# A change to a kernel

A Trainium2 kernel in Tile for eight cores. Each change is traced through the code before it is run; then its result is given, and at the end why.

## The inputs

From the reference program:

~~~python
D_MODEL = 2048
BATCH = 1
SEQ = 512
DEPTH = 1
CONV_WIDTH = D_MODEL // 2
CONV_K = 3
HEAD_DIM = 128
ATTN_WIDTH = D_MODEL // 2
N_HEADS = ATTN_WIDTH // HEAD_DIM
D_FF = 4 * D_MODEL
BLOCK_Q = 128
EPS = 1e-6
SPLIT_SIZES = (CONV_WIDTH, CONV_WIDTH, CONV_WIDTH,
               ATTN_WIDTH, ATTN_WIDTH, ATTN_WIDTH,
               N_HEADS, D_MODEL, D_MODEL)
IN_COLS = sum(SPLIT_SIZES)
SPLIT_POINTS = tuple(int(v) for v in np.cumsum(SPLIT_SIZES)[:-1])
kernel_name = "hybrid_conv_fox_gated_block"
_drawn_inputs = setup_float32
def setup_float32(seed: int = 0) -> dict:
    key = jax.random.key(0)
    ks = jax.random.split(key, 14)
    nrm = jax.random.normal
    x = nrm(ks[0], (BATCH, SEQ, D_MODEL), jnp.float32)
    g_mix = 1.0 + 0.02 * nrm(ks[1], (DEPTH, D_MODEL), jnp.float32)
    w_in = nrm(ks[2], (DEPTH, D_MODEL, IN_COLS), jnp.float32) * D_MODEL ** -0.5
    b_f = 2.0 + 0.5 * nrm(ks[3], (DEPTH, N_HEADS), jnp.float32)
    b_gate = 0.02 * nrm(ks[4], (DEPTH, 2 * D_MODEL), jnp.float32)
    conv_w = nrm(ks[5], (DEPTH, CONV_K, CONV_WIDTH), jnp.float32) * CONV_K ** -0.5
    w_conv_out = nrm(ks[6], (DEPTH, CONV_WIDTH, D_MODEL), jnp.float32) * CONV_WIDTH ** -0.5
    w_attn_out = nrm(ks[7], (DEPTH, ATTN_WIDTH, D_MODEL), jnp.float32) * ATTN_WIDTH ** -0.5
    w_mix_out = nrm(ks[8], (DEPTH, D_MODEL, D_MODEL), jnp.float32) * D_MODEL ** -0.5
    g_mlp = 1.0 + 0.02 * nrm(ks[9], (DEPTH, D_MODEL), jnp.float32)
    w_ff1 = nrm(ks[10], (DEPTH, D_MODEL, D_FF), jnp.float32) * D_MODEL ** -0.5
    w_ff2 = nrm(ks[11], (DEPTH, D_FF, D_MODEL), jnp.float32) * D_FF ** -0.5
    g_final = 1.0 + 0.02 * nrm(ks[12], (D_MODEL,), jnp.float32)
    return {"x": x, "g_mix": g_mix, "w_in": w_in, "b_f": b_f, "b_gate": b_gate,
            "conv_w": conv_w, "w_conv_out": w_conv_out, "w_attn_out": w_attn_out,
            "w_mix_out": w_mix_out, "g_mlp": g_mlp, "w_ff1": w_ff1, "w_ff2": w_ff2,
            "g_final": g_final}
def setup_float32(seed=0):
    import zlib
    import numpy as np
    out = dict(_drawn_inputs(seed))
    spreads = {}
    factors = {'g_mix': 2.867, 'b_gate': 8.0, 'g_mlp': 11.716, 'g_final': 8.474}
    for name, (base, spread) in spreads.items():
        noise = np.random.default_rng([zlib.crc32(name.encode()), seed]).standard_normal(out[name].shape)
        drawn = base * np.exp(spread * noise) if base else spread * noise
        out[name] = __import__('jax').numpy.asarray(drawn.astype(out[name].dtype))
    for name, factor in factors.items():
        out[name] = (out[name] * factor).astype(out[name].dtype)
    return out
def setup_inputs():
    return {k: jnp.asarray(v).astype(jnp.bfloat16) for k, v in setup_float32(0).items()}
~~~

## The kernel

This version passes the check below.

~~~python
from contextlib import ExitStack
import concourse.bass as bass
from concourse import mybir
BF = mybir.dt.bfloat16
F32 = mybir.dt.float32
ACT = mybir.ActivationFunctionType
ALU = mybir.AluOpType
ET = mybir.EngineType
AX = mybir.AxisListType
C8 = ("core_a", "core_b", "hbm")
GROUPS = [list(range(8))]
D, S, KT = 2048, 512, 16
EPS = 1e-6
RD = D ** -0.5
NEG = -1e30
NLE = "natural_log_exp_and_others"
SYNC = mybir.DependencyInfo(mybir.DependencyClass.Sync, mybir.DependencyReason.DATA)
def input_shard_spec():
    return {
        "x": (None, C8, None),
        "b_f": (None, C8),
        "conv_w": (None, None, C8),
        "w_conv_out": (None, None, C8),
        "w_attn_out": (None, None, C8),
        "w_mix_out": (None, None, C8),
        "g_mlp": (None, C8),
        "w_ff1": (None, None, C8),
    }
def kernel(tc, ins, outs):
    nc = tc.nc
    out = outs[0]
    x = ins["x"][0]
    w_in = ins["w_in"][0].rearrange("(k p) c -> p k c", p=128)
    with (
        tc.sbuf_pool(name="const", bufs=1) as cp,
        tc.sbuf_pool(name="wts", bufs=1) as wp,
        tc.sbuf_pool(name="act", bufs=1) as ap,
        tc.sbuf_pool(name="tmp", bufs=3) as tp,
        tc.psum_pool(name="mm", bufs=1) as mmp,
        tc.psum_pool(name="att", bufs=4) as atp,
        tc.manual_schedule(engines={ET.PE, ET.Activation, ET.DVE, ET.SP}),
    ):
        banks = [mmp.tile([128, 512], F32, name=f"bank{i}") for i in range(4)]
        turn = iter(range(10**6))
        def bank():
            return banks[next(turn) % 4]
        def after(dma, ins):
            tc.add_manual_dep(dma.ins, ins.ins.name, SYNC, reason="load paced by compute")
        head = ap.tile([128, 4, 1024], BF, name="head", tag="gm0")
        xs = head[:, 0]
        vrow = cp.tile([16, 128], BF, name="vrow")
        vrow2 = cp.tile([9, 128], BF, name="vrow2")
        for i in range(2):
            cols = slice(256 * i, 256 * i + 256)
            nc.sync.dma_start(out=xs.rearrange("p (j c) -> p j c", j=2)[:, :, cols],
                              in_=x.rearrange("t (h j c) -> (t h) j c", h=2, j=2)[:, :, cols])
            if i == 0:
                nc.sync.dma_start(out=vrow[:], in_=ins["g_mix"][0].rearrange("(k p) -> k p", p=128))
        apid = nc.scalar.partition_id()
        pid = nc.sync.partition_id()
        def load_in(name, off, width, n, step=KT):
            t = wp.tile([128, KT, width], BF, name=name, tag="w8" if n == 256 else "w4", bufs=2 if n == 256 else 6)
            for k in range(0, KT, step):
                loads.append(nc.sync.dma_start(out=t[:, k:k + step, 0:n], in_=w_in[:, k:k + step, bass.ds(pid * n + off, n)]))
            return t
        loads = []
        wgc = wp.tile([128, KT, 256], BF, name="wgc", tag="w8", bufs=2)
        def load_gc(eng, pid, q):
            return eng.dma_start(out=wgc[:].rearrange("p (j q) c -> p j q c", q=4)[:, :, q, :],
                                 in_=w_in.rearrange("p (j q) c -> p j q c", q=4)[:, :, q, bass.ds(pid * 256 + 6152, 256)])
        for q in range(2):
            load_gc(nc.scalar, apid, q)
        nc.scalar.preload_act_table_set(NLE)
        bf_c = cp.tile([128, 1], BF, name="bf_c")
        gfin = cp.tile([128, 256], BF, name="gfin")
        xw = ap.tile([128, 2 * D], BF, name="xw", tag="gm1")[0:64, 0:D]
        idb = cp.tile([128, 128], BF, name="idb")
        nc.gpsimd.memset(idb[:], 0.0)
        nc.gpsimd.affine_select(out=idb[:], in_=idb[:], compare_op=ALU.not_equal, fill=1.0, base=0,
                                pattern=[[-1, 128]], channel_multiplier=1)
        idf = cp.tile([128, 128], F32, name="idf")
        onef = cp.tile([128, 128], F32, name="onef")
        upf = cp.tile([128, 128], F32, name="upf")
        bones = cp.tile([128, 128], BF, name="bones")
        pairs = cp.tile([128, 128], F32, name="pairs")
        zb = cp.tile([128, 512], BF, name="zb")
        epsc = cp.tile([128, 1], F32, name="epsc")
        nc.vector.memset(zb[:], 0.0)
        red2 = cp.tile([128, 64], F32, name="red2")
        nc.vector.tensor_reduce(out=red2[:], in_=idb[:].rearrange("p (t h) -> p t h", h=2), axis=AX.X, op=ALU.add)
        nc.vector.tensor_copy(pairs[:].rearrange("p (t h) -> p t h", h=2),
                              red2[:].unsqueeze(2).to_broadcast([128, 64, 2]))
        nc.vector.memset(epsc[:], EPS)
        nc.gpsimd.tensor_copy(idf[:], idb[:])
        nc.gpsimd.memset(onef[:], 1.0)
        nc.gpsimd.affine_select(out=upf[:], in_=onef[:], compare_op=ALU.is_ge, fill=0.0, base=0,
                                pattern=[[1, 128]], channel_multiplier=-1)
        def open_group(dsts):
            group = ExitStack()
            cc = group.enter_context(tc.collective(replica_groups=GROUPS, shared_outs=dsts, sems=len(dsts)))
            return group, cc, iter(cc.sems)
        def gather(grp, dst, src, pattern="R p f -> S p R f", **kw):
            _, cc, sems = grp
            s = next(sems)
            inc = cc.remote_dma_broadcast_einops(dst, src, remote_sem=s, repeat=pattern, **kw)
            cc.wait_inc(s, inc, acquire=[dst])
        def alltoall(grp, dst, src, pattern, sizes):
            _, cc, sems = grp
            s = next(sems)
            inc = cc.remote_dma_broadcast_einops(dst, src, remote_sem=s, rearrange=pattern, sizes=sizes)
            cc.wait_inc(s, inc, acquire=[dst])
        hT = ap.tile([128, 8, 8, 2, 64], BF, name="hT", tag="hx")
        ORDER = [0, 4, 1, 5, 2, 6, 3, 7]
        r1b = ap.tile([128, S], F32, name="r1b")
        r1s = ap.tile([128, S], F32, name="r1s")
        xo = ap.tile([64, 8, 256], BF, name="xo")
        g0 = open_group([*(hT[:, i] for i in range(8)), r1b[:], xo[:]])
        def rstd(o, ms):
            t = tp.tile([128, 1], F32, name="lnv", tag="lnv")
            nc.scalar.activation(out=t[:], in_=ms, func=ACT.Ln, bias=epsc[:])
            nc.scalar.activation(out=o, in_=t[:], func=ACT.Exp, scale=-0.5)
        vecs = cp.tile([128, 16], F32, name="vecs")
        ss1 = cp.tile([128, 1], F32, name="ss1")
        r1 = cp.tile([128, 1], F32, name="r1")
        def keep_busy(n, w=512):
            warm = bank()
            for _ in range(n):
                nc.tensor.matmul(warm[:, 0:w], lhsT=zb[:, 0:128], rhs=zb[:, 0:w], start=True, stop=True)
        keep_busy(5)
        vps = atp.tile([128, 16], BF, name="vps", tag="att")
        nc.tensor.transpose(vps[:], vrow[:], idb[0:16, 0:16])
        nc.vector.tensor_copy(vecs[:], vps[:])
        nc.scalar.activation(out=head[:, 1], in_=xs, func=ACT.Square, scale=RD, accum_out=ss1[:])
        evac = []
        for i, c in enumerate(ORDER):
            ps = atp.tile([128, 128], BF, name="ps", tag="att")
            nc.tensor.transpose(ps[:], xs[:, c * 128:(c + 1) * 128], idb[:])
            own = head[:, 2, i * 128:(i + 1) * 128].rearrange("p (h t) -> p h t", h=2)
            evac.append(nc.vector.tensor_tensor(
                out=own, in0=ps[:].rearrange("p (t h) -> p h t", h=2),
                in1=vecs[:].rearrange("p (h c) -> p h c", h=2)[:, :, c:c + 1].to_broadcast([128, 2, 64]), op=ALU.mult))
            gather(g0, hT[:, i], own, "R p h t -> S p R h t")
            keep_busy(1, 128)
        rps = atp.tile([128, 1], F32, name="rps", tag="att")
        nc.tensor.matmul(rps[:], lhsT=pairs[:], rhs=ss1[:], start=True, stop=True)
        keep_busy(1)
        rstd(r1[:], rps[:])
        red = cp.tile([128, 16], F32, name="red")
        nc.vector.tensor_reduce(out=red[:], in_=idf[:].rearrange("p (c t) -> p t c", c=8), axis=AX.X, op=ALU.add)
        nc.vector.tensor_copy(bones[:].rearrange("p (c t) -> p c t", c=8),
                              red[:].unsqueeze(1).to_broadcast([128, 8, 16]))
        for q in (2, 3):
            after(load_gc(nc.sync, pid, q), evac[2])
        wq = load_in("wq", 3072, 128, 128, 4)
        after(loads[0], evac[7])
        for h in range(2):
            nc.sync.dma_start(
                out=vrow2[5 + 2 * h:7 + 2 * h, :],
                in_=ins["b_gate"][0][bass.ds(pid * 256 + h * D, 256)].rearrange("(m p) -> m p", p=128))
        nc.sync.dma_start(out=vrow2[0:2, :], in_=ins["g_mlp"][0].rearrange("(k p) -> k p", p=128))
        nc.sync.dma_start(out=vrow2[2:5, :], in_=ins["conv_w"][0])
        with nc.allow_non_contiguous_dma(reason="small"):
            nc.sync.dma_start(out=bf_c[:], in_=ins["b_f"][:, :].to_broadcast([128, 1]))
        wk = load_in("wk", 4096, 128, 128, 8)
        wv = load_in("wv", 5120, 130, 128)
        with nc.allow_non_contiguous_dma(reason="one column"):
            nc.sync.dma_start(out=wv[:, :, 128:129], in_=w_in[:, :, bass.ds(pid + 6144, 1)])
        crow = cp.tile([128, 128], BF, name="crow")
        selb = cp.tile([128, 4, 128], BF, name="selb")
        parts = cp.tile([128, 4], F32, name="parts")
        nc.vector.memset(crow[:], 0.0)
        nc.vector.tensor_reduce(out=parts[:], in_=idf[:, 0:96].rearrange("p (s t) -> p t s", s=3)[:, 0:4, :], axis=AX.X, op=ALU.add)
        nc.vector.tensor_copy(selb[:], parts[:].unsqueeze(2).to_broadcast([128, 4, 128]))
        bff = cp.tile([128, 1], F32, name="bff")
        vec2 = cp.tile([128, 9], F32, name="vec2")
        gmf, convf, bgf = vec2[:, 0:2], vec2[:, 2:5], vec2[:, 5:9]
        def proj(w, lo, t0=0, n=512, hook=(-1, None)):
            ps = bank()
            for k in range(KT):
                if k == hook[0]:
                    hook[1]()
                i, j = ORDER.index(k % 8), k // 8
                last = nc.tensor.matmul(ps[:, 0:n], lhsT=w[:, k, lo:lo + 128],
                                        rhs=hT[:, i, t0 // 64:(t0 + n) // 64, j, :], start=(k == 0), stop=(k == KT - 1))
            return ps, last
        gates = ap.tile([128, 4, S], F32, name="gates", tag="gu")
        def gate_out(ps, g, t0, n):
            t = tp.tile([128, S], F32, name="gt", tag="gt", bufs=2)
            nc.vector.tensor_tensor(out=t[:, 0:n], in0=ps[:, 0:n], in1=r1b[:, t0:t0 + n], op=ALU.mult)
            nc.scalar.activation(out=gates[:, g, t0:t0 + n], in_=t[:, 0:n], func=ACT.Sigmoid, bias=bgf[:, g:g + 1])
        hs = [ap.tile([128, 4, 2, S], BF, name=f"hs{i}", tag="t8", bufs=2) for i in range(2)]
        early = [bank() for m in range(2)]
        for i, c in enumerate(ORDER):
            for m in range(2):
                for j in range(2):
                    nc.tensor.matmul(early[m][:], lhsT=wgc[:, 8 * j + c, m * 128:(m + 1) * 128], rhs=hT[:, i, :, j, :],
                                     start=(i + j == 0), stop=(i + j == 8))
            nc.vector.tensor_copy(hs[i // 4][:, i % 4].rearrange("p j (r t) -> p r j t", r=8), hT[:, i])
        dgr = cp.tile([128, 64], F32, name="dgr")
        nc.vector.tensor_scalar(out=dgr[:], in0=idf[:].rearrange("p (t h) -> p t h", h=2)[:, :, 0], scalar1=r1[:],
                                scalar2=None, op0=ALU.mult)
        rown = cp.tile([128, 64], F32, name="rown")
        def send_r1():
            rrow = atp.tile([128, 64], F32, name="rrow", tag="att")
            nc.tensor.matmul(rrow[:], lhsT=onef[:], rhs=dgr[:], start=True, stop=True)
            sent = nc.scalar.copy(out=rown[:], in_=rrow[:])
            gather(g0, r1b[:].rearrange("p (r t) -> p r t", r=8), rown[:], "R p t -> S p R t")
            after(nc.sync.dma_start(out=xw, in_=x), sent)
            alltoall(g0, xo[:], xw, "R t (S f) -> S t R f", dict(S=8, R=8))
            g0[0].close()
        qT = ap.tile([128, S], BF, name="qT")
        kT = ap.tile([128, S], BF, name="kT")
        pq, _ = proj(wq, 0)
        v2 = atp.tile([128, 9], BF, name="v2", tag="att")
        nc.tensor.transpose(v2[:], vrow2[:], idb[0:9, 0:9])
        nc.vector.tensor_copy(vec2[:], v2[:])
        nc.vector.tensor_copy(bff[:], bf_c[:])
        pk, _ = proj(wk, 0, hook=(4, send_r1))
        wcc = load_in("wcc", 1024, 128, 128)
        ra = tp.tile([128, 256], F32, name="ra", tag="s1", bufs=5)
        nc.vector.tensor_scalar(out=ra[0:4, 0:128], in0=r1b[0:4, 0:128], scalar1=idf[0:4, 0:1], scalar2=None, op0=ALU.mult)
        for b in range(1, 4):
            nc.vector.scalar_tensor_tensor(out=ra[0:4, 0:128], in0=r1b[0:4, b * 128:(b + 1) * 128], scalar=idf[0:4, b:b + 1],
                                           in1=ra[0:4, 0:128], op0=ALU.mult, op1=ALU.add)
        for m in range(2):
            gate_out(early[m], m, 0, 512)
        nc.scalar.preload_act_table_set(NLE)
        r1c = cp.tile([128, 4], F32, name="r1c")
        v = ap.tile([128, 4, 128], BF, name="v")
        fl = cp.tile([128, 4], F32, name="fl")
        def values(b, ps):
            for i, c in enumerate(ORDER):
                for j in range(2):
                    nc.tensor.matmul(ps[:, 0:129], lhsT=hs[i // 4][:, i % 4, j, b * 128:(b + 1) * 128],
                                     rhs=wv[:, 8 * j + c, 0:129], start=(i + j == 0), stop=(i + j == 8))
        def values_out(b, ps):
            nc.vector.tensor_scalar(out=fl[:, b:b + 1], in0=ps[:, 128:129], scalar1=r1c[:, b:b + 1], scalar2=bff[:],
                                    op0=ALU.mult, op1=ALU.add)
            nc.vector.tensor_scalar(out=v[:, b, :], in0=ps[:, 0:128], scalar1=r1c[:, b:b + 1], scalar2=None, op0=ALU.mult)
        pv = [atp.tile([128, 512], F32, name="pv", tag="att") for b in range(2)] + [bank() for b in range(2)]
        values(0, pv[0])
        values(1, pv[1])
        rcp = atp.tile([128, 4], F32, name="rcp", tag="att")
        nc.tensor.matmul(rcp[:], lhsT=ra[0:4, 0:128], rhs=idf[0:4, 0:4], start=True, stop=True)
        sent = nc.vector.tensor_copy(r1c[:], rcp[:])
        wcv = load_in("wcv", 2048, 128, 128)
        after(loads[-1], sent)
        wcb = load_in("wcb", 0, 128, 128)
        wga = load_in("wga", 8200, 256, 256)
        wbr = wp.tile([128, 32, 256], BF, name="wbr", tag="wbr")
        wco, wao, wmx = wbr[:, 0:8], wbr[:, 8:16], wbr[:, 16:32]
        nc.sync.dma_start(out=wco, in_=ins["w_conv_out"][0].rearrange("(k p) c -> p k c", p=128))
        nc.sync.dma_start(out=wao, in_=ins["w_attn_out"][0].rearrange("(k p) c -> p k c", p=128))
        nc.sync.dma_start(out=wmx, in_=ins["w_mix_out"][0].rearrange("(k p) c -> p k c", p=128))
        gown = cp.tile([128, 256], BF, name="gown")
        nc.sync.dma_start(out=gown[:], in_=ins["g_final"][bass.ds(pid * 256, 256)].unsqueeze(0).to_broadcast([128, 256]))
        wf1 = [wp.tile([128, 16, 256], BF, name=f"wf1_{a}", tag="f1", bufs=4) for a in range(4)]
        wf1s = ins["w_ff1"][0].rearrange("(k p) (a c) -> p a k c", p=128, a=4)
        def load_f1(i):
            a, k = i // 2, i % 2 * 8
            return nc.sync.dma_start(out=wf1[a][:, k:k + 8, :], in_=wf1s[:, a, k:k + 8, :])
        for i in range(3):
            load_f1(i)
        values_out(0, pv[0])
        values_out(1, pv[1])
        nc.vector.tensor_tensor(out=qT[:], in0=pq[:], in1=r1b[:], op=ALU.mult)
        values(2, pv[2])
        values_out(2, pv[2])
        values(3, pv[3])
        values_out(3, pv[3])
        ga_all = [ap.tile([128, 8, 512], BF, name=f"ga_all{h}", tag=f"gm{h}") for h in range(2)]
        mg_all = [ap.tile([128, 2, 8, 256], BF, name=f"mg_all{h}", tag="t8", bufs=2) for h in range(2)]
        mg = [ap.tile([128, 512], BF, name=f"mg{h}") for h in range(2)]
        h2 = [ap.tile([128, 512], BF, name=f"h2{h}") for h in range(2)]
        x2t = ap.tile([128, 4, 256], BF, name="x2t")
        x2r = ap.tile([128, 4, 256], BF, name="x2r")
        g1 = open_group([ga_all[0][:], ga_all[1][:]])
        nabs = cp.tile([128, 4], F32, name="nabs")
        nc.vector.scalar_tensor_tensor(out=nabs[:], in0=fl[:], scalar=-1.0, in1=fl[:], op0=ALU.mult, op1=ALU.min)
        nc.vector.tensor_tensor(out=kT[:], in0=pk[:], in1=r1b[:], op=ALU.mult)
        ef = cp.tile([128, 4], F32, name="ef")
        nc.scalar.activation(out=ef[:], in_=nabs[:], func=ACT.Exp)
        lf = cp.tile([128, 4], F32, name="lf")
        nc.scalar.activation(out=lf[:], in_=ef[:], func=ACT.Ln, bias=1.0)
        logf = cp.tile([128, 4], F32, name="logf")
        nc.vector.scalar_tensor_tensor(out=logf[:], in0=fl[:], scalar=0.0, in1=lf[:], op0=ALU.min, op1=ALU.subtract)
        pref = cp.tile([128, 4], F32, name="pref")
        nc.vector.memset(pref[:, 0:1], 0.0)
        for j in range(1, 4):
            nc.vector.tensor_tensor(out=pref[:, j:j + 1], in0=pref[:, j - 1:j], in1=logf[:, j - 1:j], op=ALU.add)
        nc.vector.tensor_tensor(out=r1s[:], in0=r1b[:], in1=r1b[:], op=ALU.mult)
        ca = [ap.tile([128, 2, 256], BF, name=f"ca{h}") for h in range(2)]
        ncb = ap.tile([128, S], F32, name="ncb")
        scale = float(128) ** -0.5
        def scores(bs):
            mid = []
            for b in bs:
                w = 128 * (b + 1)
                sp = atp.tile([128, 512], F32, name="sp", tag="att")
                nc.tensor.matmul(sp[:, 0:w], lhsT=qT[:, b * 128:(b + 1) * 128], rhs=kT[:, 0:w], start=True, stop=True)
                lg = tp.tile([128, 512], F32, name="lg", tag="lg", bufs=2)
                if b:
                    nc.vector.scalar_tensor_tensor(out=lg[:, 0:w - 128], in0=sp[:, 0:w - 128], scalar=scale, in1=ncb[:, 0:w - 128],
                                                   op0=ALU.mult, op1=ALU.add)
                nc.vector.scalar_tensor_tensor(out=lg[:, w - 128:w], in0=sp[:, w - 128:w], scalar=scale, in1=ncm[:, b, :],
                                               op0=ALU.mult, op1=ALU.add)
                nmx = tp.tile([128, 1], F32, name="nmx", tag="nmx")
                nc.vector.tensor_reduce(out=nmx[:], in_=lg[:, 0:w], axis=AX.X, op=ALU.max, negate=True)
                pe = tp.tile([128, 512], F32, name="pe", tag="pe", bufs=2)
                sm = tp.tile([128, 1], F32, name="sm", tag="sm")
                nc.scalar.activation(out=pe[:, 0:w], in_=lg[:, 0:w], func=ACT.Exp, bias=nmx[:], accum_out=sm[:])
                mid.append((w, pe, sm))
            out = []
            for w, pe, sm in mid:
                rs = tp.tile([128, 1], F32, name="rs", tag="rs")
                nc.vector.reciprocal(out=rs[:], in_=sm[:])
                pb = tp.tile([128, 512], BF, name="pb", tag="pb", bufs=2)
                nc.vector.tensor_scalar(out=pb[:, 0:w], in0=pe[:, 0:w], scalar1=rs[:], scalar2=None, op0=ALU.mult)
                out.append(pb)
            return out
        def weigh_t(b, pb):
            pt = atp.tile([128, 4, 128], BF, name="pt", tag="att")
            for j in range(b + 1):
                nc.tensor.transpose(pt[:, j, :], pb[:, j * 128:(j + 1) * 128], idb[:])
            pts = tp.tile([128, 4, 128], BF, name="pts", tag="pts", bufs=2)
            nc.vector.tensor_copy(pts[:, 0:b + 1, :], pt[:, 0:b + 1, :])
            return pts
        def weigh_v(b, pts):
            op = atp.tile([128, 512], F32, name="op", tag="att")
            for j in range(b + 1):
                last = nc.tensor.matmul(op[:, 0:128], lhsT=v[:, j, :], rhs=pts[:, j, :], start=(j == 0), stop=(j == b))
            nc.scalar.copy(out=ca[b // 2][:, 1, (b % 2) * 128:(b % 2 + 1) * 128], in_=op[:, 0:128])
            return last
        def running_sum():
            cps = atp.tile([128, 512], F32, name="cps", tag="att")
            nc.tensor.matmul(cps[0:4, 0:128], lhsT=logf[:], rhs=upf[:], start=True, stop=False)
            nc.tensor.matmul(cps[0:4, 0:128], lhsT=pref[:], rhs=onef[:], start=False, stop=True)
            rest = tp.tile([128, 2, 128], F32, name="rest", tag="lg", bufs=2)
            midp = tp.tile([128, 128], BF, name="midp", tag="pb", bufs=2)
            nc.vector.tensor_scalar(out=crow[0:4], in0=cps[0:4, 0:128], scalar1=-1.0, scalar2=None, op0=ALU.mult)
            nc.vector.scalar_tensor_tensor(out=rest[0:4, 0, :], in0=cps[0:4, 0:128], scalar=-1.0, in1=crow[0:4],
                                           op0=ALU.mult, op1=ALU.subtract)
            nc.vector.tensor_copy(midp[0:4], rest[0:4, 0, :])
            nc.vector.tensor_tensor(out=crow[64:68], in0=rest[0:4, 0, :], in1=midp[0:4], op=ALU.subtract)
            nc.vector.tensor_copy(crow[32:36], midp[0:4])
        pcc, _ = proj(wcc, 0, hook=(8, running_sum))
        tcc = tp.tile([128, S], F32, name="tcc", tag="gt", bufs=2)
        bc = atp.tile([128, 512], F32, name="bc", tag="att")
        for j in range(4):
            nc.tensor.matmul(bc[:, j * 128:(j + 1) * 128], lhsT=selb[:, j, :], rhs=crow[:], start=True, stop=True)
        nc.vector.tensor_copy(ncb[:], bc[:])
        ncm = tp.tile([128, 4, 128], F32, name="ncm", tag="gt", bufs=2)
        for b in range(4):
            nc.gpsimd.affine_select(out=ncm[:, b, :], in_=ncb[:, b * 128:(b + 1) * 128], compare_op=ALU.is_ge, fill=NEG,
                                    base=0, pattern=[[-1, 128]], channel_multiplier=1)
        pb0, pb1 = scores((0, 1))
        nc.vector.tensor_tensor(out=tcc[:], in0=pcc[:], in1=r1s[:], op=ALU.mult)
        u = ap.tile([128, S + 2], F32, name="u")
        nc.vector.memset(u[:, 0:2], 0.0)
        y = ap.tile([128, S], F32, name="y")
        pcv, _ = proj(wcv, 0)
        p0 = weigh_t(0, pb0)
        p1 = weigh_t(1, pb1)
        pb2, pb3 = scores((2, 3))
        nc.vector.tensor_tensor(out=u[:, 2:S + 2], in0=pcv[:], in1=tcc[:], op=ALU.mult)
        nc.vector.tensor_scalar(out=y[:], in0=u[:, 0:S], scalar1=convf[:, 0:1], scalar2=None, op0=ALU.mult)
        for j in (1, 2):
            nc.vector.scalar_tensor_tensor(out=y[:], in0=u[:, j:S + j], scalar=convf[:, j:j + 1], in1=y[:],
                                           op0=ALU.mult, op1=ALU.add)
        nc.vector.tensor_tensor(out=y[:], in0=y[:], in1=r1b[:], op=ALU.mult)
        pcb, _ = proj(wcb, 0)
        weigh_v(0, p0)
        weigh_v(1, p1)
        p2 = weigh_t(2, pb2)
        p3 = weigh_t(3, pb3)
        for h in range(2):
            nc.vector.tensor_tensor(out=ca[h][:, 0, :], in0=pcb[:, h * 256:(h + 1) * 256],
                                    in1=y[:, h * 256:(h + 1) * 256], op=ALU.mult)
        gather(g1, ga_all[0][:], ca[0][:].rearrange("p a t -> p (a t)"))
        ga0, _ = proj(wga, 0)
        weigh_v(2, p2)
        lpv = weigh_v(3, p3)
        gather(g1, ga_all[1][:], ca[1][:].rearrange("p a t -> p (a t)"))
        gate_out(ga0, 2, 0, 512)
        ga1, _ = proj(wga, 128)
        gate_out(ga1, 3, 0, 512)
        nc.scalar.preload_act_table_set(NLE)
        after(load_f1(3), lpv)
        after(load_f1(4), lpv)
        g1[0].close()
        x2_t = ap.tile([128, 2, 2, 8, 256], BF, name="x2_t", tag="hx")
        g2 = open_group([mg_all[0][:, 0], mg_all[0][:, 1], mg_all[1][:, 0], mg_all[1][:, 1],
                         x2_t[:, 0, 0], x2_t[:, 0, 1], x2_t[:, 1, 0], x2_t[:, 1, 1], x2r[:]])
        for h in range(2):
            for m in range(2):
                br = []
                for a, w in ((0, wco), (1, wao)):
                    ps = bank()
                    for k in range(8):
                        last = nc.tensor.matmul(ps[:, 0:256], lhsT=w[:, k, m * 128:(m + 1) * 128],
                                                rhs=ga_all[h][:, k, a * 256:(a + 1) * 256], start=(k == 0), stop=(k == 7))
                    t = tp.tile([128, 256], F32, name="brt", tag="s1", bufs=5)
                    nc.vector.tensor_tensor(out=t[:], in0=ps[:, 0:256], in1=gates[:, 2 * a + m, h * 256:(h + 1) * 256],
                                            op=ALU.mult)
                    br.append(t)
                last = nc.vector.tensor_tensor(out=mg[h][:, m * 256:(m + 1) * 256], in0=br[0][:], in1=br[1][:], op=ALU.add)
                gather(g2, mg_all[h][:, m], mg[h][:, m * 256:(m + 1) * 256])
            after(load_f1(5 + h), last)
        xbs = []
        for h in range(2):
            pss = [bank() for m in range(2)]
            for m in range(2):
                for i in range(4):
                    nc.tensor.matmul(pss[m][:, i * 64:(i + 1) * 64], lhsT=xo[:, 4 * h + i, m * 128:(m + 1) * 128],
                                     rhs=idb[0:64, 0:64], start=(i == 0), stop=False)
            for m in range(2):
                ps = pss[m]
                for k in range(KT):
                    last = nc.tensor.matmul(ps[:, 0:256], lhsT=wmx[:, k % 8 * 2 + k // 8, m * 128:(m + 1) * 128],
                                            rhs=mg_all[h][:, k // 8, k % 8, :],
                                            start=False, stop=(k == KT - 1))
                fed = nc.vector.tensor_scalar(out=h2[h][:, m * 256:(m + 1) * 256], in0=ps[:, 0:256], scalar1=gmf[:, m:m + 1],
                                        scalar2=None, op0=ALU.mult)
                xb = tp.tile([128, 256], BF, name="xb", tag="xb", bufs=4)
                nc.scalar.copy(out=xb[:], in_=ps[:, 0:256])
                xbs.append((h, m, xb))
                gather(g2, x2_t[:, h, m], h2[h][:, m * 256:(m + 1) * 256])
            if h == 0:
                after(load_f1(7), fed)
        def residual_rows():
            for h, m, xb in xbs:
                pt = atp.tile([128, 2, 128], BF, name="x2p", tag="att")
                for i in range(2):
                    nc.tensor.transpose(pt[:, i, :], xb[:, i * 128:(i + 1) * 128], idb[:])
                nc.vector.tensor_copy(x2t[:, 2 * h:2 * h + 2, m * 128:(m + 1) * 128], pt[:])
            alltoall(g2, x2r[:], x2t[:], "R (S t) b f -> S (R t) b f", dict(S=8, R=8, t=16))
            g2[0].close()
        uT = ap.tile([128, 4, 8, 128], BF, name="uT", tag="gu")
        def up(f, h):
            ps = bank()
            for k in range(KT):
                nc.tensor.matmul(ps[:, 0:256], lhsT=wf1[f // 2][:, k % 8 * 2 + k // 8, (f % 2) * 128:(f % 2 + 1) * 128],
                                 rhs=x2_t[:, h, k // 8, k % 8, :],
                                 start=(k == 0), stop=(k == KT - 1))
            t = tp.tile([128, 2, 128], F32, name="rl", tag="s1", bufs=5)
            nc.scalar.activation(out=t[:].rearrange("p b t -> p (b t)"), in_=ps[:, 0:256], func=ACT.Relu)
            nc.vector.tensor_tensor(out=uT[:, 2 * h:2 * h + 2, f, :], in0=t[:], in1=t[:], op=ALU.mult)
        wf2s = ins["w_ff2"][0].rearrange("(k p) c -> p k c", p=128)
        wf2, wf2c = [], []
        for i in range(4):
            t = wp.tile([128, 1, D], BF, name=f"wf2_{i}", tag="w4", bufs=6)
            d = nc.sync.dma_start(out=t[:], in_=wf2s[:, bass.ds(pid * 8 + i, 1), :])
            if i == 0:
                after(d, fed)
            wf2.append(t[:, 0, :])
        for i in range(2):
            t = wp.tile([128, 2, D], BF, name=f"wf2_{4 + i}", tag="w8", bufs=2)
            nc.sync.dma_start(out=t[:], in_=wf2s[:, bass.ds(pid * 8 + 4 + 2 * i, 2), :])
            wf2 += [t[:, 0, :], t[:, 1, :]]
        for c in range(8):
            nc.sync.dma_start(out=gfin[16 * c:16 * c + 16, :],
                              in_=ins["g_final"][c * 256:(c + 1) * 256].unsqueeze(0).to_broadcast([16, 256]))
        def load_columns(a):
            t = wp.tile([128, 16, 256], BF, name=f"wf2c_{a}", tag="f1", bufs=4)
            for k in (0, 8):
                nc.sync.dma_start(out=t[:, k:k + 8, :], in_=wf2s[:, 16 * a + k:16 * a + k + 8, bass.ds(pid * 256, 256)])
            wf2c.append(t)
        ss = cp.tile([128, 4], F32, name="ss")
        r2 = cp.tile([128, 4], F32, name="r2")
        ssp = cp.tile([128, 1], F32, name="ssp")
        ssg = cp.tile([128, 8], F32, name="ssg")
        r2c = cp.tile([128, 1], F32, name="r2c")
        r2s = cp.tile([128, 1], F32, name="r2s")
        x2h = tp.tile([128, 256], BF, name="x2h", tag="xb", bufs=4)
        x2l = tp.tile([128, 256], BF, name="x2l", tag="xb", bufs=4)
        def inverse(o, ms):
            t = tp.tile([128, 4], F32, name="ms", tag="ms")[:, 0:o.shape[1]]
            nc.vector.tensor_scalar(out=t, in0=ms, scalar1=EPS, scalar2=None, op0=ALU.add)
            nc.vector.reciprocal(out=o, in_=t)
        def squares(o, i, scale=RD):
            sq = tp.tile([128, 256], F32, name="sq", tag="s1", bufs=5)
            nc.scalar.activation(out=sq[:, 0:i.shape[1]], in_=i, func=ACT.Square, scale=scale, accum_out=o)
        parts_of = {}
        def split(key, sums):
            part = tp.tile([128, 2, 4], BF, name="part", tag="part")[:, :, 0:sums.shape[1]]
            nc.vector.tensor_copy(part[:, 0], sums)
            nc.vector.tensor_tensor(out=part[:, 1], in0=sums, in1=part[:, 0], op=ALU.subtract)
            parts_of[key] = part
        def over_chunks(o, key):
            for i in range(2):
                nc.tensor.matmul(o, lhsT=bones[:], rhs=parts_of[key][:, i], start=(i == 0), stop=(i == 1))
        def mlp_scale():
            pss = atp.tile([128, 8], F32, name="pss", tag="att")
            over_chunks(pss[:, 0:4], "mlp")
            inverse(r2[:], pss[:, 0:4])
            sc = cp.tile([128, 1], F32, name="sc")
            nc.vector.tensor_reduce(out=sc[:], in_=ssg[:], axis=AX.X, op=ALU.add)
            inverse(r2c[:], sc[:])
            nc.vector.tensor_scalar(out=r2s[:], in0=r2c[:], scalar1=RD, scalar2=None, op0=ALU.mult)
            nc.vector.tensor_scalar(out=sc[:], in0=sc[:], scalar1=EPS, scalar2=None, op0=ALU.add)
            x2s = tp.tile([128, 256], F32, name="x2s", tag="s1", bufs=5)
            nc.vector.tensor_scalar(out=x2s[:], in0=x2t[:, 3, :], scalar1=sc[:], scalar2=None, op0=ALU.mult)
            nc.vector.tensor_copy(x2h[:], x2s[:])
            nc.vector.tensor_tensor(out=x2l[:], in0=x2s[:], in1=x2h[:], op=ALU.subtract)
        lo = [ap.tile([128, 2, D], BF, name=f"lo{h}", tag="t8", bufs=2) for h in range(2)]
        pr = [lo[h][:, 0].rearrange("p (r f) -> p r f", r=8) for h in range(2)]
        fall = [lo[h][:, 1] for h in range(2)]
        ut3 = wp.tile([128, 8, 8, 128], BF, name="ut3", tag="wbr")
        steps = [(f, h) for h in range(2) for f in range(4)] + [(f, h) for a in (2, 3) for h in range(2) for f in (2 * a, 2 * a + 1)]
        for i, (f, h) in enumerate(steps):
            if i == 1:
                residual_rows()
                g3 = open_group([ssg[:], ut3[:], pr[0], pr[1], fall[0]])
            up(f, h)
            if i == 4:
                squares(ssp[:], x2t[:, 3, :])
                gather(g3, ssg[:].unsqueeze(2), ssp[:], "R p f -> S p R f")
            if i == 7:
                for b in range(4):
                    squares(ss[:, b:b + 1], x2r[:, b, :])
            if i == 8:
                split("mlp", ss[:])
            if i == 10:
                mlp_scale()
            if i in (5, 7, 11, 15):
                load_columns(len(wf2c))
        gather(g3, ut3[:], uT[:, 3], "R p f t -> S p R f t")
        po = [ap.tile([128, 2, D], BF, name=f"po{h}", tag=f"gm{h}") for h in range(2)]
        hi = ap.tile([128, 4 * D], BF, name="hi", tag="hx")
        pr.append(hi[:, 0:D].rearrange("p (r f) -> p r f", r=8))
        fall.append(hi[:, D:2 * D])
        last_in = [hi[:, (4 + n) * 1024:(5 + n) * 1024].rearrange("p (r f) -> p r f", r=8) for n in range(2)]
        sg = cp.tile([128, 8, 2], F32, name="sg")
        last_out = po[1][:, 1]
        def down(b, grp, hooks={}):
            p = po[b // 2][:, b % 2]
            for c in range(4):
                if c in hooks:
                    hooks[c]()
                ps = bank()
                for f in range(8):
                    nc.tensor.matmul(ps[:], lhsT=uT[:, b, f, :], rhs=wf2[f][:, c * 512:(c + 1) * 512],
                                     start=(f == 0), stop=(f == 7))
                if c % 2:
                    nc.scalar.copy(out=p[:, c * 512:(c + 1) * 512], in_=ps[:])
                else:
                    nc.vector.tensor_copy(p[:, c * 512:(c + 1) * 512], ps[:])
            alltoall(grp, pr[b], p.rearrange("p (c f) -> p c f", c=8), "R (S t) c f -> S (c t) R f",
                     dict(S=8, R=8, t=16))
        y3s = {}
        def total(b):
            pa = tp.tile([128, 256], F32, name="pa", tag="s1", bufs=5)
            nc.vector.tensor_reduce(out=pa[:], in_=pr[b].rearrange("p r f -> p f r"), axis=AX.X, op=ALU.add)
            y3 = tp.tile([128, 256], F32, name="y3", tag="s1", bufs=5)
            nc.vector.scalar_tensor_tensor(out=y3[:], in0=pa[:], scalar=r2[:, b:b + 1], in1=x2r[:, b, :],
                                           op0=ALU.mult, op1=ALU.add)
            s3 = tp.tile([128, 1], F32, name="s3", tag="s3")
            squares(s3[:], y3[:])
            yg = tp.tile([128, 256], F32, name="yg", tag="yg", bufs=2)
            nc.vector.tensor_tensor(out=yg[:], in0=y3[:], in1=gfin[:], op=ALU.mult)
            split(b, s3[:])
            y3s[b] = yg
        def norm(b, grp):
            yg = y3s[b]
            pss3 = atp.tile([128, 8], F32, name="pss3", tag="att")
            over_chunks(pss3[:, 0:1], b)
            r3 = tp.tile([128, 1], F32, name="r3", tag="r3")
            rstd(r3[:], pss3[:, 0:1])
            fin = ap.tile([128, 256], BF, name=f"fin{b}")
            nc.vector.tensor_scalar(out=fin[:], in0=yg[:], scalar1=r3[:], scalar2=None, op0=ALU.mult)
            gather(grp, fall[b], fin[:], "R (c t) f -> S (R t) (c f)", sizes=dict(R=8, c=8, t=16))
            nc.sync.dma_start(out=out[0, b * 128:(b + 1) * 128, :], in_=fall[b])
        down(0, g3)
        down(1, g3, {2: lambda: total(0)})
        g3[0].close()
        g4 = open_group([pr[2], fall[1], fall[2], last_in[0], sg[:], last_in[1]])
        norm(0, g3)
        down(2, g4, {2: lambda: total(1)})
        mine = hi[:, 3 * D:3 * D + 256]
        s3p = cp.tile([128, 2], F32, name="s3p")
        hooks = {8: lambda: norm(1, g4), 24: lambda: total(2), 48: lambda: norm(2, g4)}
        for n in range(2):
            cols = slice(128 * n, 128 * n + 128)
            ps = bank()
            for i, part in enumerate((x2h, x2l)):
                nc.tensor.matmul(ps[:, 0:128], lhsT=idb[:], rhs=part[:, cols], start=(i == 0), stop=False)
            for k in range(64):
                if k % 2 == 0 and 32 * n + k // 2 in hooks:
                    hooks[32 * n + k // 2]()
                nc.tensor.matmul(ps[:, 0:128], lhsT=ut3[:, k // 8, k % 8, :], rhs=wf2c[k // 16][:, k % 16, cols],
                                 start=False, stop=(k == 63))
            squares(s3p[:, n:n + 1], ps[:, 0:128], r2s[:])
            if n:
                gather(g4, sg[:], s3p[:], "R p f -> S p R f")
            nc.vector.scalar_tensor_tensor(out=mine[:, cols], in0=ps[:, 0:128], scalar=r2c[:], in1=gown[:, cols],
                                           op0=ALU.mult, op1=ALU.mult)
            gather(g4, last_in[n], mine[:, cols], "R p f -> S p R f")
        s3 = tp.tile([128, 1], F32, name="s3", tag="s3")
        nc.vector.tensor_reduce(out=s3[:], in_=sg[:], axis=AX.XY, op=ALU.add)
        r3 = tp.tile([128, 1], F32, name="r3", tag="r3")
        rstd(r3[:], s3[:])
        def scaled(eng, n, c, d):
            o = last_out[:, c * 256:d * 256].rearrange("p (r f) -> p r f", f=256)[:, :, n * 128:(n + 1) * 128]
            if eng is nc.scalar:
                eng.mul(out=o, in_=last_in[n][:, c:d], mul=r3[:])
            else:
                eng.tensor_scalar(out=o, in0=last_in[n][:, c:d], scalar1=r3[:], scalar2=None, op0=ALU.mult)
        scaled(nc.vector, 0, 0, 2)
        scaled(nc.scalar, 0, 2, 8)
        for c, d, q in ((0, 2, nc.sync), (2, 6, nc.sync), (6, 8, nc.scalar)):
            scaled(nc.vector, 1, c, d)
            q.dma_start(out=out[0, 384:512, c * 256:d * 256], in_=last_out[:, c * 256:d * 256])
        g4[0].close()
~~~

## The check

Each version is built for the chip and then run in the instruction-level simulator with its race detector on. The run must end, and the outputs must be finite and agree with the reference within bounds. A version can fail by a data race, a semaphore race, a deadlock, NaN or inf, wrong values, a read of memory that it has not written, or a refusal by the build. The simulator fills memory that was never written with NaN and refuses most reads of bytes that still belong to an earlier tile. Tile gives a tile its slot at its first write; tiles of one tag take their slots in the order in which the code first writes them, while other ready work may be reordered; a deadlock over slots is found when the kernel is built.

## Change 1, to the kernel above

~~~diff
--- before.py
+++ after.py
@@ -149,10 +149,38 @@
         nc.vector.tensor_reduce(out=red[:], in_=idf[:].rearrange("p (c t) -> p t c", c=8), axis=AX.X, op=ALU.add)
         nc.vector.tensor_copy(bones[:].rearrange("p (c t) -> p c t", c=8),
                               red[:].unsqueeze(1).to_broadcast([128, 8, 16]))
-        for q in (2, 3):
-            after(load_gc(nc.sync, pid, q), evac[2])
+        after(load_gc(nc.sync, pid, 2), evac[2])
+        bff = cp.tile([128, 1], F32, name="bff")
+        vec2 = cp.tile([128, 9], F32, name="vec2")
+        gmf, convf, bgf = vec2[:, 0:2], vec2[:, 2:5], vec2[:, 5:9]
+        def proj(w, lo, t0=0, n=512, hook=(-1, None)):
+            ps = bank()
+            for k in range(KT):
+                if k == hook[0]:
+                    hook[1]()
+                i, j = ORDER.index(k % 8), k // 8
+                last = nc.tensor.matmul(ps[:, 0:n], lhsT=w[:, k, lo:lo + 128],
+                                        rhs=hT[:, i, t0 // 64:(t0 + n) // 64, j, :], start=(k == 0), stop=(k == KT - 1))
+            return ps, last
+        gates = ap.tile([128, 4, S], F32, name="gates", tag="gu")
+        def gate_out(ps, g, t0, n):
+            t = tp.tile([128, S], F32, name="gt", tag="gt", bufs=2)
+            scaled_in = nc.vector.tensor_tensor(out=t[:, 0:n], in0=ps[:, 0:n], in1=r1b[:, t0:t0 + n], op=ALU.mult)
+            nc.scalar.activation(out=gates[:, g, t0:t0 + n], in_=t[:, 0:n], func=ACT.Sigmoid, bias=bgf[:, g:g + 1])
+            return scaled_in
+        hs = [ap.tile([128, 4, 2, S], BF, name=f"hs{i}", tag="t8", bufs=2) for i in range(2)]
+        early = [bank() for m in range(2)]
+        hcopy = []
+        for i, c in enumerate(ORDER):
+            for m in range(2):
+                for j in range(2):
+                    nc.tensor.matmul(early[m][:], lhsT=wgc[:, 8 * j + c, m * 128:(m + 1) * 128], rhs=hT[:, i, :, j, :],
+                                     start=(i + j == 0), stop=(i + j == 8))
+            hcopy.append(nc.vector.tensor_copy(hs[i // 4][:, i % 4].rearrange("p j (r t) -> p r j t", r=8), hT[:, i]))
+            if i == 0:
+                after(load_gc(nc.sync, pid, 3), hcopy[0])
         wq = load_in("wq", 3072, 128, 128, 4)
-        after(loads[0], evac[7])
+        after(loads[0], hcopy[3])
         for h in range(2):
             nc.sync.dma_start(
                 out=vrow2[5 + 2 * h:7 + 2 * h, :],
@@ -171,31 +199,6 @@
         nc.vector.memset(crow[:], 0.0)
         nc.vector.tensor_reduce(out=parts[:], in_=idf[:, 0:96].rearrange("p (s t) -> p t s", s=3)[:, 0:4, :], axis=AX.X, op=ALU.add)
         nc.vector.tensor_copy(selb[:], parts[:].unsqueeze(2).to_broadcast([128, 4, 128]))
-        bff = cp.tile([128, 1], F32, name="bff")
-        vec2 = cp.tile([128, 9], F32, name="vec2")
-        gmf, convf, bgf = vec2[:, 0:2], vec2[:, 2:5], vec2[:, 5:9]
-        def proj(w, lo, t0=0, n=512, hook=(-1, None)):
-            ps = bank()
-            for k in range(KT):
-                if k == hook[0]:
-                    hook[1]()
-                i, j = ORDER.index(k % 8), k // 8
-                last = nc.tensor.matmul(ps[:, 0:n], lhsT=w[:, k, lo:lo + 128],
-                                        rhs=hT[:, i, t0 // 64:(t0 + n) // 64, j, :], start=(k == 0), stop=(k == KT - 1))
-            return ps, last
-        gates = ap.tile([128, 4, S], F32, name="gates", tag="gu")
-        def gate_out(ps, g, t0, n):
-            t = tp.tile([128, S], F32, name="gt", tag="gt", bufs=2)
-            nc.vector.tensor_tensor(out=t[:, 0:n], in0=ps[:, 0:n], in1=r1b[:, t0:t0 + n], op=ALU.mult)
-            nc.scalar.activation(out=gates[:, g, t0:t0 + n], in_=t[:, 0:n], func=ACT.Sigmoid, bias=bgf[:, g:g + 1])
-        hs = [ap.tile([128, 4, 2, S], BF, name=f"hs{i}", tag="t8", bufs=2) for i in range(2)]
-        early = [bank() for m in range(2)]
-        for i, c in enumerate(ORDER):
-            for m in range(2):
-                for j in range(2):
-                    nc.tensor.matmul(early[m][:], lhsT=wgc[:, 8 * j + c, m * 128:(m + 1) * 128], rhs=hT[:, i, :, j, :],
-                                     start=(i + j == 0), stop=(i + j == 8))
-            nc.vector.tensor_copy(hs[i // 4][:, i % 4].rearrange("p j (r t) -> p r j t", r=8), hT[:, i])
         dgr = cp.tile([128, 64], F32, name="dgr")
         nc.vector.tensor_scalar(out=dgr[:], in0=idf[:].rearrange("p (t h) -> p t h", h=2)[:, :, 0], scalar1=r1[:],
                                 scalar2=None, op0=ALU.mult)
@@ -222,8 +225,7 @@
         for b in range(1, 4):
             nc.vector.scalar_tensor_tensor(out=ra[0:4, 0:128], in0=r1b[0:4, b * 128:(b + 1) * 128], scalar=idf[0:4, b:b + 1],
                                            in1=ra[0:4, 0:128], op0=ALU.mult, op1=ALU.add)
-        for m in range(2):
-            gate_out(early[m], m, 0, 512)
+        gated = [gate_out(early[m], m, 0, 512) for m in range(2)]
         nc.scalar.preload_act_table_set(NLE)
         r1c = cp.tile([128, 4], F32, name="r1c")
         v = ap.tile([128, 4, 128], BF, name="v")
@@ -242,9 +244,9 @@
         values(1, pv[1])
         rcp = atp.tile([128, 4], F32, name="rcp", tag="att")
         nc.tensor.matmul(rcp[:], lhsT=ra[0:4, 0:128], rhs=idf[0:4, 0:4], start=True, stop=True)
-        sent = nc.vector.tensor_copy(r1c[:], rcp[:])
+        nc.vector.tensor_copy(r1c[:], rcp[:])
         wcv = load_in("wcv", 2048, 128, 128)
-        after(loads[-1], sent)
+        after(loads[-1], gated[0])
         wcb = load_in("wcb", 0, 128, 128)
         wga = load_in("wga", 8200, 256, 256)
         wbr = wp.tile([128, 32, 256], BF, name="wbr", tag="wbr")
~~~

### Trace

**Step 1. The hunks, in order.**
- Hunk 1a: only `load_gc(nc.sync, pid, 2)` stays paced by `evac[2]`. The q=3 load moves into the `early` loop, traced after i=0 and paced by `hcopy[0]`. It touches `wgc` (tag w8).
- Hunk 1b: `bff`, `vec2`, its slices, `proj`, `gates`, `gate_out`, `hs`, `early` and the `early` loop move ahead of the `wq` load. `gate_out` now returns its DVE instruction, and the `hs` copies are collected in `hcopy`.
- Hunk 1c: `loads[0]`, the first `wq` piece, is paced by `hcopy[3]` instead of `evac[7]`.
- Hunk 2: the old copy of that block is removed. The `crow`, `parts` and `selb` work on DVE now follows the `hs` copies.
- Hunk 3: the two `gate_out` results go into `gated`.
- Hunk 4: the `wcv` load is paced by `gated[0]` instead of the `r1c` copy, and the name `sent` goes.

**Step 2. Which rows of `wgc` does each trip read, and does q=3 come before its reader?**
The view `"p (j q) c -> p j q c"` with q=4 makes k = 4j + q. Load q=3 therefore writes k = 3, 7, 11, 15. The matmuls read `wgc[:, 8 * j + c]` with c from `ORDER = [0, 4, 1, 5, 2, 6, 3, 7]`.
- i=0, c=0: k = 0, 8, in q=0.
- i=1, c=4: k = 4, 12, in q=0.
- i=2, c=1: k = 1, 9, in q=1. i=3, c=5: k = 5, 13, in q=1.
- i=4, c=2: k = 2, 10, in q=2. i=5, c=6: k = 6, 14, in q=2.
- i=6, c=3: k = 3, 11, in q=3. i=7, c=7: k = 7, 15, in q=3.

The q=3 load is traced at the end of trip 0, and its first true reader is trip 6. Tile therefore sees a write followed by reads and generates the wait. No NaN is read. Loads q=0 and q=1 come from the scalar queue, and q=2 is traced before the loop.

**Step 3. Does the late write collide with trip 0's reads of the same tile?**
Trip 0 reads rows 0 and 8, while the load writes rows 3, 7, 11, 15. Each row is 256 columns × 2 = 512 bytes, so the bytes are disjoint. Suppose the tracker treats the strided write as a range instead. The load would then wait for trip 0's matmuls, and trip 1's matmuls would wait for the load. Nothing that trip 0 needs waits for the q=3 load, so that costs time and closes no cycle.

**Step 4. Can SP stall for ever on `hcopy[0]`?**
The chain is: load q=3 waits for the DVE copy of `hT[:, 0]`, which waits for the arrival of gather 0 from all cores. Gather 0 is traced after `evac[0]`, which needs `xs`, `vecs` and a PE transpose. All eight `gather(g0, hT[:, i], ...)` calls precede the new load in the code. Whichever queue issues them, SP's held load is not ahead of them. On DVE the entries ahead of `hcopy[0]` are the `evac` ops and the `red` and `bones` ops. They need `idf`, from a gpsimd copy, and nothing from SP beyond `x` and `vrow`, which were loaded first. ACT's `rstd` depends on `rps`, whose inputs are local. No path returns to the q=3 load.

**Step 5. And on `hcopy[3]` for `wq`?**
`hcopy[3]` copies `hT[:, 3]` into `hs[0][:, 3]`. DVE executes `hcopy[0..2]` before it, each needing only its own gather. PE's trips 6 and 7 need q=3, which sits ahead of `wq` on SP, and no `hs` copy reads a PE result from the loop. SP order is q=2, q=3, `wq`, the small rows, `wk`, `wv`. The first reader of `wq` is `proj(wq, 0)`, after the loop. `loads[0]` is still `wq`'s first piece, because `load_gc` does not append to `loads`. No cycle.

**Step 6. PSUM banks.**
Calls to `bank()` before `early`: one in `keep_busy(5)`, eight in the transposes' loop, one in the last `keep_busy(1)`, ten in all. `early` takes turns 10 and 11, banks 2 and 3. The code skipped by the move makes no `bank()` call, so the numbers are unchanged. `pq` takes bank 0, `pk` bank 1, and `pv[2]` and `pv[3]` take 2 and 3 after the `gate_out` reads. Each accumulation still starts only at `i + j == 0` and ends at `i + j == 8`, which is i=7, j=1. Since i=1, j=0 gives 1, exactly one matmul per bank starts the group.

**Step 7. Tags and names.**
Tag t8 sees `hs0`, `hs1`, then `mg_all`, then `lo`, as before. Tag w8: `wgc`, then `wga`. Tag w4: `wq`, `wk`, `wv`, `wcc`, `wcv`, `wcb` fill six slots in the same order. Tag gt: two `gate_out` tiles, then `tcc` and `ncm`. `gates` still leads tag gu. No tile grows.
`vec2` and `bff` are only allocated earlier. Their writers, the copies from `v2` and `bf_c`, still precede `gate_out(early[m], ...)`. `sent` inside `send_r1` is local, and no later line at the outer level uses the name.

**Step 8. Moved DVE work.**
`crow`, `parts` and `selb` now come after `hcopy[7]`. The readers of `crow` and `selb` are `running_sum` and the `bc` matmuls, far later. The Trainium skill's page on VectorE says consecutive ops are not a fence for a read after a write. Tile's semaphores cover `parts` into `selb`, and the pair is unchanged.

**Step 9. Does pacing `wcv` by `gated[0]` lose an order or make a cycle?**
`gated[0]` reads `early[0]` and `r1b`. `r1b` arrives by the gather in `send_r1`, which runs at `hook=(4, send_r1)` in `proj(wk)`, before `wcc` and `wcv` on SP. Its source `rown` needs `dgr` and PE only. The `gt` tile's slot is fresh. So `gated[0]` finishes without `wcv`.
The removed wait on the `r1c` copy guarded no bytes: `wcv` takes an unused w4 slot. The following `wcb`, `wga`, `wbr` and `wf1` loads also land in unused slots. `r1c` itself is read by `values_out` through tracked dependencies.

**Step 10. Does an unpaced remote write rely on the removed waits?**
`ga_all` reuses the slots of `head` and `xw`, and `mg_all` reuses those of `hs`. These are declared in `open_group` and their tiles' accessors are the same as before, so releases still cover them. The group's internals are not printed. The group's calls keep their order relative to one another.

**Step 11. Weighing.**
No fault was found. The riskiest new access is the q=3 write of `wgc`, issued amid the matmuls that read the tile. It is closed by load q=3 writing rows 3, 7, 11, 15, first read at trip 6, with the pacing on `hcopy[0]`, which needs gather 0 and the DVE work ahead of it. The forecast is that the check passes, with a small remainder for a wait cycle in the unprinted collective code.

Verdict before the run: it passes the check (chance of passing: 93 in 100).

### Result

The version passed the check.

## Why change 1 passed

A near version read memory that it had not written, or went out of bounds:

~~~text
concourse.bass_interp.WorkerFailure: Worker process crashed during simulation: 1 (exit code 1), 2 (exit code 1), 3 (exit code 1), 4 (exit code 1), 5 (exit code 1), 6 (exit code 1), 7 (exit code 1), 8 (exit code 1)
Worker 1 raised RuntimeError: Attempt to read data for sbuf tensor wgc_128 (id: 9) accessed memory that's uninitialized
(The other workers' errors are in this exception's `raised`, and on stderr.)
~~~

From that version to this one:

~~~diff
--- before.py
+++ after.py
@@ -178,5 +178,6 @@
                                      start=(i + j == 0), stop=(i + j == 8))
             hcopy.append(nc.vector.tensor_copy(hs[i // 4][:, i % 4].rearrange("p j (r t) -> p r j t", r=8), hT[:, i]))
-        after(load_gc(nc.sync, pid, 3), hcopy[0])
+            if i == 0:
+                after(load_gc(nc.sync, pid, 3), hcopy[0])
         wq = load_in("wq", 3072, 128, 128, 4)
         after(loads[0], hcopy[3])
~~~

The riskiest point is the last quarter of `wgc`. The view `"p (j q) c -> p j q c"` with q=4 makes load 3 write rows 3, 7, 11 and 15. The `early` matmuls read `wgc[:, 8 * j + c]`, and with `ORDER` ending in 3, 7 these rows are first needed at i=6 (c=3: rows 3 and 11) and then at i=7 (rows 7 and 15).

The deciding rule comes from Tile and the message: dependencies follow the order in which the code writes instructions, so a read placed before the write has no write to wait for. Here `if i == 0:` puts `load_gc(nc.sync, pid, 3)` inside the loop after trip 0, ahead of trip 6 in the code, so the matmuls wait for it. Its pacing, `after(..., hcopy[0])`, needs the arrival of `hT[:, 0]` and the DVE work written before that copy, none of which needs this load, so nothing circles back.

The near version issued the same load after the whole loop. Trips 6 and 7 then read rows nothing had yet been ordered to write, and the simulator stopped with `sbuf tensor wgc_128` "accessed memory that's uninitialized". The message names the tensor, not the instruction; the reader is likely the trip 6 matmul on row 3.

In the kernel before the change, all four loads stood before the loop.

On a chip. No chip run of this version is shown, and a pass in the simulator leaves that open.

The trace in hindsight. The forecast was right. Step 2 decided it: it maps q=3 to rows 3, 7, 11, 15, finds the first reader at trip 6, and sees the load traced at the end of trip 0. That is the very point on which the near version failed. The counts hold on recounting: ten `bank()` calls before `early`, hence banks 2 and 3, and six w4 slots for `wq`, `wk`, `wv`, `wcc`, `wcv`, `wcb`. No step's conclusion is false, but lists in steps 9 and 4 are short. Step 9's "needs `dgr` and PE only" leaves out ACT, since `nc.scalar.copy(out=rown[:], in_=rrow[:])` writes `rown` and `dgr` needs `r1` from `rstd`. Step 4's list of DVE entries ahead of `hcopy[0]` leaves out the setup ops and the `vecs` copy. None of these DVE entries waits for the paced loads, and the `rown` copy does not wait for `wcv`. Step 3's case of a tracker that uses ranges is a supposition, and step 10 rests on unprinted collective internals, as it says. The pass settles, for this build and simulator run, the doubts of steps 4, 5 and 9 about a wait cycle on `hcopy[0]`, `hcopy[3]` or `gated[0]`.

To carry over. When a Tile load is moved later in the code to pace it, work out which rows it writes and which loop trip first reads them, and check that the load is still written before that trip; a pacing edge does not replace that order.
